# A change to a kernel

A Trainium2 kernel in Tile. Each change is traced through the code before it is run; then its result is given, and at the end why.

## The inputs

From the reference program:

~~~python
D_MODEL = 1024
BATCH = 1
SEQ = 256
DEPTH = 1
HEAD_DIM = 64
SB_HEADS = 8
SB_WIDTH = SB_HEADS * HEAD_DIM
RWKV_HEADS = 8
RWKV_WIDTH = RWKV_HEADS * HEAD_DIM
DECAY_RANK = 64
ICLR_RANK = 64
GATE_RANK = 128
RWKV_COLS = 3 * RWKV_WIDTH + DECAY_RANK + ICLR_RANK + GATE_RANK
IN_COLS = 3 * SB_WIDTH + RWKV_COLS + 2 * D_MODEL
PLE_DIM = 256
N_EXPERTS = 32
TOP_K = 4
EXPERT_HIDDEN = D_MODEL
SWIGLU_LIMIT = 7.0
SWIGLU_ALPHA = 1.702
Q_BLOCK = 128
MOE_BLOCK = 256
RMS_EPS = 1e-5
GN_EPS = 64e-5
kernel_name = "hybrid_stickbreak_rwkv7_moe_block"
_drawn_inputs = setup_inputs
def setup_inputs(seed: int = 0) -> dict:
    key = jax.random.key(seed)
    ks = jax.random.split(key, 32)
    L, D, E, F = DEPTH, D_MODEL, N_EXPERTS, EXPERT_HIDDEN
    nrm = lambda k, shape, s: jax.random.normal(k, shape, jnp.float32) * s
    return {
        "x": nrm(ks[0], (BATCH, SEQ, D), 1.0),
        "p": nrm(ks[1], (L, BATCH, SEQ, PLE_DIM), 1.0),
        "mix_norm_g": 1.0 + nrm(ks[2], (L, D), 0.02),
        "w_in": nrm(ks[3], (L, D, IN_COLS), D ** -0.5),
        "rwkv_mu": jax.random.uniform(ks[4], (L, RWKV_COLS), jnp.float32),
        "rwkv_w0": jax.random.uniform(ks[5], (L, RWKV_WIDTH), jnp.float32, -4.0, 1.0),
        "rwkv_w_up": nrm(ks[6], (L, DECAY_RANK, RWKV_WIDTH), 0.5 * DECAY_RANK ** -0.5),
        "rwkv_a0": nrm(ks[7], (L, RWKV_WIDTH), 0.1),
        "rwkv_a_up": nrm(ks[8], (L, ICLR_RANK, RWKV_WIDTH), ICLR_RANK ** -0.5),
        "rwkv_g_up": nrm(ks[9], (L, GATE_RANK, RWKV_WIDTH), GATE_RANK ** -0.5),
        "rwkv_k_k": 0.85 + nrm(ks[10], (L, RWKV_WIDTH), 0.05),
        "rwkv_k_a": 1.0 + nrm(ks[11], (L, RWKV_WIDTH), 0.05),
        "rwkv_r_k": nrm(ks[12], (L, RWKV_HEADS, HEAD_DIM), 0.1),
        "rwkv_lnx_w": 1.0 + nrm(ks[13], (L, RWKV_WIDTH), 0.02),
        "rwkv_lnx_b": nrm(ks[14], (L, RWKV_WIDTH), 0.01),
        "w_out_a": nrm(ks[15], (L, SB_WIDTH, D), SB_WIDTH ** -0.5),
        "w_out_b": nrm(ks[16], (L, RWKV_WIDTH, D), RWKV_WIDTH ** -0.5),
        "w_out": nrm(ks[17], (L, D, D), D ** -0.5),
        "ffn_norm_g": 1.0 + nrm(ks[18], (L, D), 0.02),
        "router_w": nrm(ks[19], (L, D, E), D ** -0.5),
        "router_b": nrm(ks[20], (L, E), 0.01),
        "exp_w1": nrm(ks[21], (L, E, D, 2 * F), D ** -0.5),
        "exp_b1": nrm(ks[22], (L, E, 2 * F), 0.01),
        "exp_w2": nrm(ks[23], (L, E, F, D), F ** -0.5),
        "exp_b2": nrm(ks[24], (L, E, D), 0.01),
        "ple_norm_g": 1.0 + nrm(ks[25], (L, D), 0.02),
        "ple_gate_w": nrm(ks[26], (L, D, D), D ** -0.5),
        "ple_proj_w": nrm(ks[27], (L, PLE_DIM, D), PLE_DIM ** -0.5),
        "final_norm_g": 1.0 + nrm(ks[28], (D,), 0.02),
    }
def setup_inputs(seed=0):
    import zlib
    import numpy as np
    out = dict(_drawn_inputs(seed))
    spreads = {}
    factors = {'rwkv_lnx_w': 2.733,
     'rwkv_lnx_b': 8.764,
     'exp_b1': 8.0,
     'exp_b2': 8.0,
     'ple_norm_g': 47.72,
     'final_norm_g': 7.513}
    for name, (base, spread) in spreads.items():
        noise = np.random.default_rng([zlib.crc32(name.encode()), seed]).standard_normal(out[name].shape)
        drawn = base * np.exp(spread * noise) if base else spread * noise
        out[name] = __import__('jax').numpy.asarray(drawn.astype(out[name].dtype))
    for name, factor in factors.items():
        out[name] = (out[name] * factor).astype(out[name].dtype)
    return out
~~~

## The kernel

This version passes the check below. Parts that the changes do not touch are left out, as marked.

~~~python
import math
from contextlib import ExitStack
import concourse.bass as bass
import concourse.tile as tile
from concourse import mybir
from concourse.bass import ds
from concourse._compat import with_exitstack
F32 = mybir.dt.float32
F32R = mybir.dt.float32r
I32 = mybir.dt.int32
U32 = mybir.dt.uint32
AF = mybir.ActivationFunctionType
OP = mybir.AluOpType
AX = mybir.AxisListType
PSUM = bass.MemoryType.PSUM
P = 128
D = 1024
KT = 8
S = 256
TB = 2
NE = 32
TOPK = 4
CAP = 64
# ... lines 24 to 40 left out
    dbg=None, stop=99,
):
    nc = tc.nc
    V, A, G, PE = nc.vector, nc.scalar, nc.gpsimd, nc.tensor
    if dbg is None:
        dbg = lambda name, ap_: None
# ... lines 47 to 50 left out
    cst = ctx.enter_context(tc.tile_pool(name="cst", bufs=1))
    stream = ctx.enter_context(tc.tile_pool(name="stream", bufs=2))
    small = ctx.enter_context(tc.tile_pool(name="small", bufs=2))
    def mm(o, l, r, start, stop):
        PE.matmul(o, l, r, start=start, stop=stop)
    pro = ExitStack()
    gpool = pro.enter_context(tc.tile_pool(name="gpool", bufs=1, side="right"))
    apB = pro.enter_context(tc.tile_pool(name="apB", bufs=1, side="right"))
    apool_cm = ExitStack()
    ap_ = apool_cm.enter_context(tc.tile_pool(name="apool", bufs=1))
    x_sb = ap_.tile([P, TB, D], F32, tag="AR", name="x_sb")
    xv = x.rearrange("(tb q) d -> q tb d", q=P)
    for tb in range(TB):
# ... lines 64 to 84 left out
    def load_piece(src, shape, pool=None):
        st = (pool or stream).tile([P, 2048], F32, tag="st", name="st", bufs=2)
        nc.sync.dma_start(st.rearrange("q (a b) -> q a b", b=shape[1]), src)
        return st
    def split_piece(st, shape, pool=None):
        wh = (pool or stream).tile([P, 2048], F32R, tag="wh", name="wh", bufs=1 if pool else 2)
        wl = (pool or stream).tile([P, 2048], F32R, tag="wl", name="wl", bufs=1 if pool else 2)
        A.activation(wh, st, AF.Copy)
        V.tensor_tensor(wl, st, wh.bitcast(F32), op=OP.subtract)
        return (wh.rearrange("q (a b) -> q a b", b=shape[1]),
                wl.rearrange("q (a b) -> q a b", b=shape[1]))
# ... lines 96 to 99 left out
    ident = cst.tile([P, P], F32, name="ident")
    V.tensor_scalar(ident, d0, 0.0, None, op0=OP.is_equal)
# ... lines 102 to 104 left out
    V.tensor_scalar(triu, d0, 0.0, None, op0=OP.is_gt)
    iota64 = cst.tile([P, 2, CAP], F32, name="iota64")
    G.iota(iota64, pattern=[[0, 2], [1, CAP]], base=1, channel_multiplier=0,
           allow_small_or_imprecise_dtypes=True)
    iota32 = cst.tile([P, NE], F32, name="iota32")
    G.iota(iota32, pattern=[[1, NE]], base=0, channel_multiplier=0,
           allow_small_or_imprecise_dtypes=True)
    i2 = cst.tile([P, CAP], F32, name="i2")
    V.tensor_tensor(i2, ident[:, 0:64], ident[:, 64:128], op=OP.add)
# ... lines 114 to 116 left out
    V.tensor_copy(identr, ident)
    tri_ge = ap_.tile([P, P], F32, tag="tri_ge", name="tri_ge")
    V.tensor_scalar(tri_ge, d0, 0.0, None, op0=OP.is_le)
# ... lines 120 to 126 left out
    V.tensor_tensor(rowi, rowi, coli, op=OP.bitwise_xor)
# ... lines 128 to 130 left out
    V.tensor_scalar(blk, xg, 64.0, None, op0=OP.is_lt)
    ltm = ap_.tile([P, P], F32, tag="e6", name="ltm")
    V.tensor_scalar(ltm, d0, 0.0, None, op0=OP.is_lt)
    V.tensor_tensor(xg, xg, ltm, op=OP.mult)
# ... lines 135 to 139 left out
    V.tensor_tensor(lvl, lvl, ident.unsqueeze(1).to_broadcast([P, 7, P]), op=OP.add)
# ... lines 141 to 144 left out
    V.tensor_scalar(hge, hsel, 0.0, None, op0=OP.is_ge)
    V.scalar_tensor_tensor(hsel, hsel, 64.0, hge, op0=OP.is_lt, op1=OP.mult)
    pps_cm = ExitStack()
    pps = pps_cm.enter_context(tc.tile_pool(name="pps", bufs=2, space=PSUM))
    def bank(tag, bufs):
        return pps.tile([P, 512], F32, tag=tag, name=tag, bufs=bufs)
    def rstd_of(ss, n, scale, eps, tag):
        ms = small.tile([P, n], F32, tag=tag + "m", name=tag + "m")
        V.tensor_scalar(ms, ss, scale, eps, op0=OP.mult, op1=OP.add)
# ... lines 154 to 156 left out
    def norm_T(src, junk, gcols, hH, hL, tag):
        ss = small.tile([P, TB], F32, tag="nss", name="nss")
        for tb in range(TB):
            A.activation(junk[tb], src[:, tb, :], AF.Square, accum_out=ss[:, tb:tb + 1])
        rs = rstd_of(ss, TB, 1.0 / D, RMS_EPS, "n")
        for tb in range(TB):
            if tb == 0:
                V.tensor_scalar(junk[tb], src[:, tb, :], rs[:, tb:tb + 1], None, op0=OP.mult)
            else:
                A.activation(junk[tb], src[:, tb, :], AF.Copy, scale=rs[:, tb:tb + 1])
        for k2 in range(4):
            ps = bank(tag, 2)
            for i in range(2):
                for tb in range(TB):
                    kt = 2 * k2 + i
                    PE.transpose(ps[:, i * 256 + tb * 128:i * 256 + (tb + 1) * 128],
                                 junk[tb][:, kt * P:(kt + 1) * P], ident)
# ... lines 174 to 181 left out
    PE.transpose(psp[:, 0:NROW], prow, ident[0:NROW, 0:NROW])
# ... lines 183 to 186 left out
    V.tensor_scalar(omu, col("mu", 0, 14), -1.0, 1.0, op0=OP.mult, op1=OP.add)
    oka = ap_.tile([P, 4], F32, tag="oka", name="oka")
    V.tensor_scalar(oka, col("ka", 0, 4), -1.0, 1.0, op0=OP.mult, op1=OP.add)
    def z_T(w, ps):
        wh, wl = w
        for i in range(2):
            o = ps[:, i * 256:(i + 1) * 256]
            cs = slice(i * P, (i + 1) * P)
            for kt in range(KT):
                mm(o, wh[:, kt, cs], hTH[:, kt, :], kt == 0, False)
                mm(o, wh[:, kt, cs], hTL[:, kt, :], False, False)
                mm(o, wl[:, kt, cs], hTH[:, kt, :], False, kt == KT - 1)
                if kt % 4 == 3:
                    yield 0
    def z_tok(w, ps, lH, lL):
        wh, wl = w
        for tb in range(TB):
            o = ps[:, tb * 256:(tb + 1) * 256]
            ts_ = slice(tb * P, (tb + 1) * P)
            for kt in range(KT):
                mm(o, lH[:, kt, ts_], wh[:, kt, :], kt == 0, False)
                mm(o, lL[:, kt, ts_], wh[:, kt, :], False, False)
                mm(o, lH[:, kt, ts_], wl[:, kt, :], False, kt == KT - 1)
                if kt % 4 == 3:
                    yield 0
    def run(gen):
        for _ in gen:
            pass
    def e4(tag):
        return ap_.tile([P, 4, S], F32, tag=tag, name="t_" + tag)
    def flat(t):
        return t.rearrange("q a b -> q (a b)")
    def lerp(ps, dst, m):
        for i in range(2):
# ... lines 221 to 223 left out
            V.scalar_tensor_tensor(dst[:, i, 1:S], pv[:, 0:S - 1], mu, dst[:, i, 1:S],
                                   op0=OP.mult, op1=OP.add)
# ... lines 226 to 232 left out
    def load_next():
        if pos[0] < len(plan):
            k, c = plan[pos[0]]
            pos[0] += 1
            if k in "ab":
                src, sh = (wav if k == "a" else wbv)[:, :, c * 512:(c + 1) * 512], (4, 512)
            elif k == "o":
                src, sh = wov[:, :, c * 256:(c + 1) * 256], (8, 256)
            else:
                src, sh = w_in_v[:, :, c * 256:(c + 1) * 256], (8, 256)
            st_q.append((load_piece(src, sh), sh))
    def split_next():
        if pos[1] < len(plan):
            pos[1] += 1
            st, sh = st_q.pop(0)
            wq.append(split_piece(st, sh))
            load_next()
    def next_w():
        pos[2] += 1
        while pos[1] < min(pos[2] + 1, len(plan)):
            split_next()
        return wq.pop(0)
    for _ in range(2):
        load_next()
    dbg("@norm", None)
    hTH = ap_.tile([P, KT, S], F32R, tag="hTH", name="hTH")
    hTL = ap_.tile([P, KT, S], F32R, tag="hTL", name="hTL")
    junk = [ap_.tile([P, D], F32, tag=f"e{tb + 1}", name="junk") for tb in range(TB)]
# ... lines 261 to 267 left out
    lo = ap_.tile([P, 2, S], F32, tag="e8", name="lo")
    ps = bank("z", 2)
# ... lines 270 to 276 left out
        ps = bank("z", 2)
# ... lines 278 to 280 left out
    sg = e4("e4")
    a_t = e4("e5")
    g_t = e4("e6")
    for which in range(3):
        for c in range(2):
            ps = bank("r", 2)
            for i in range(2):
                j = 2 * c + i
                o = ps[:, i * 256:(i + 1) * 256]
                cs = slice(j * P, (j + 1) * P)
                if which == 0:
                    mm(o, wua[0:64, cs], lo[0:64, 0, :], True, True)
                elif which == 1:
                    mm(o, wua[64:128, cs], lo[64:128, 0, :], True, True)
                else:
                    mm(o, gup[:, cs], lo[:, 1, :], True, True)
            for i in range(2):
                j = 2 * c + i
                o = ps[:, i * 256:(i + 1) * 256]
                if which == 0:
                    A.activation(sg[:, j, :], o, AF.Sigmoid, bias=col("w0", j))
# ... lines 302 to 310 left out
    sg8 = sg.rearrange("q j (b t) -> q (j b) t", t=P)
    Ls8 = Ls.rearrange("q j (b t) -> q (j b) t", t=P)
    for u in range(8):
        V.tensor_tensor_scan(Ls8[:, u, :], ones, sg8[:, u, :], 0.0, OP.mult, OP.add)
# ... lines 315 to 317 left out
    V.tensor_tensor(sg, Lm, sg, op=OP.subtract)
    svx = small.tile([P, 4], F32, tag="svx", name="svx")
    V.tensor_tensor(svx, Lm[:, :, P - 1], Ls[:, :, P + 63], op=OP.add)
# ... lines 321 to 327 left out
    A.activation(Dp, sg, AF.Exp, scale=-CDEC)
    dbg("@kk", None)
    pss = bank("r", 2)
    for tb in range(TB):
# ... lines 332 to 338 left out
    def bcast_heads(src, ps2, tag, bufs):
        pst = bank(tag, bufs)
        for tb in range(TB):
            PE.transpose(pst[0:8, tb * P:(tb + 1) * P], src[:, tb * 8:tb * 8 + 8], ident)
        sT = small.tile([8, S], F32, tag="sT", name="sT", bufs=1)
        V.tensor_copy(sT, pst[0:8, 0:S])
# ... lines 345 to 350 left out
        ps = bank("z", 2)
# ... lines 352 to 367 left out
    for c in range(2):
        psv.append(bank("z", 2))
        run(z_T(next_w(), psv[c]))
    dbg("@elem", None)
    V.tensor_tensor(kp, kp, k_t, op=OP.mult)
    AR = ap_.tile([P, 4, 2, S], F32, tag="AR", name="AR")
    V.scalar_tensor_tensor(AR[:, :, 0, :], kkn, -1.0, Dp, op0=OP.mult, op1=OP.mult)
    V.tensor_tensor(a_t, kkn, a_t, op=OP.mult)
    V.tensor_tensor(AR[:, :, 1, :], r_t, Dk, op=OP.mult)
    V.tensor_tensor(a_t, a_t, Di, op=OP.mult)
    Bt = a_t
    Kt = Di
    V.tensor_tensor(Kt, kp, Di, op=OP.mult)
# ... lines 381 to 387 left out
    yaH = apB.tile([P, 4, S], F32R, tag="yaH", name="yaH")
    yaL = apB.tile([P, 4, S], F32R, tag="yaL", name="yaL")
    def rwkv_chain():
        gram = {}
        MT, T, TT, X = {}, {}, {}, {}
        for tb in range(TB):
            dbg(f"@gram{tb}", None)
            MT[tb] = ap_.tile([P, 8, P], F32R, tag=("e7", "e14")[tb], name="MT")
            for h in range(8):
                j, pp = divmod(h, 2)
                rows = slice(pp * 64, pp * 64 + 64)
                cs = slice(tb * P, (tb + 1) * P)
                ps = bank("t", 4)
                rhs = AR[rows, j, :, cs]
                mm(ps[:, 0:256], Bt[rows, j, cs], rhs, True, True)
                mm(ps[:, 256:512], Kt[rows, j, cs], rhs, True, True)
                gm = gpool.tile([P, 4, P], F32, tag=f"gm{tb}_{h}", name=f"gm{tb}_{h}")
# ... lines 405 to 407 left out
                G.tensor_tensor(MT[tb][:, h, :], gm[:, 0, :], ident, op=OP.add)
# ... lines 409 to 412 left out
        for tb in range(TB):
            ps = bank("t", 4)
            for j in range(4):
                PE.transpose(ps[:, j * P:(j + 1) * P], v_t[:, j, tb * P:(tb + 1) * P], ident)
# ... lines 417 to 430 left out
        for j in range(4):
            V.scalar_tensor_tensor(bv[:, j, :], bv[:, j, :], col("lb", j), g_t[:, j, :],
                                   op0=OP.add, op1=OP.mult)
# ... lines 434 to 436 left out
        for i, src in enumerate((Bt, Kt)):
            ps = bank("t", 4)
            for j in range(4):
                PE.transpose(ps[:, j * P:(j + 1) * P], src[:, j, 0:P], ident)
            A.activation(bktok[:, i, :], ps, AF.Copy)
            yield 0
        for tb in range(TB):
# ... lines 444 to 447 left out
        for l in range(7):
# ... lines 449 to 453 left out
            for tb, hf in groups:
                hs = slice(hf * 4, hf * 4 + 4)
# ... lines 456 to 462 left out
            for tb, hf in groups:
                hs = slice(hf * 4, hf * 4 + 4)
# ... lines 465 to 485 left out
        YT = ap_.tile([P, 4, S], F32, tag="e7", name="YT")
        for tb in range(TB):
            dbg(f"@solve{tb}", None)
            def hc(h):
                return slice(h * 64, (h + 1) * 64)
# ... lines 491 to 494 left out
            else:
                for j in range(4):
                    mm(psR[:, j * P:(j + 1) * P], AR[:, j, 0, P:S], S1[:, j, :], True, False)
# ... lines 498 to 507 left out
            for it in range(NREF):
# ... lines 509 to 512 left out
                V.tensor_tensor(sr[:, 0, :], ps, sd[:, 0, :], op=OP.add)
# ... lines 514 to 518 left out
                V.tensor_tensor(Un, ps, Uf, op=OP.add)
                Uf = Un
                yield 1
            if tb == 0:
                ps = bank("t", 4)
                for j in range(4):
                    js = slice(j * P, (j + 1) * P)
# ... lines 526 to 531 left out
            for j in range(4):
                o = ps[:, j * P:(j + 1) * P]
                if tb == 1:
                    mm(o, S1[:, j, :], AR[:, j, 1, P:S], True, False)
# ... lines 536 to 546 left out
        for c in range(2):
# ... lines 548 to 550 left out
            V.scalar_tensor_tensor(flat(yc[:, 2 * c:2 * c + 2, :]), ps, -1.0 / 64, yv,
                                   op0=OP.mult, op1=OP.add)
# ... lines 553 to 555 left out
        for tb in range(TB):
# ... lines 557 to 560 left out
        V.tensor_scalar(vv, pss[:, 0:16], 1.0 / 64, GN_EPS, op0=OP.mult, op1=OP.add)
        rv = small.tile([P, 16], F32, tag="invk", name="rv")
        G.tensor_tensor(rv, vv, nhalf, op=OP.pow)
        V.tensor_tensor(yc, yc, g_t, op=OP.mult)
        yield 3
        ybH = ap_.tile([P, 4, S], F32R, tag="e9", name="ybH")
        ybL = ap_.tile([P, 4, S], F32R, tag="e13", name="ybL")
# ... lines 568 to 571 left out
        for c in range(2):
            ycv = flat(yc[:, 2 * c:2 * c + 2, :])
            V.tensor_tensor(ycv, ycv, psb[c], op=OP.mult)
            V.tensor_tensor(ycv, ycv, flat(bv[:, 2 * c:2 * c + 2, :]), op=OP.add)
# ... lines 576 to 581 left out
    def gate_chunk(key):
        ps = bank("z", 2)
# ... lines 584 to 587 left out
        gt = gpool.tile([P, 2, S], F32, tag=f"gate{i}" if i < 4 else f"gm0_{i - 4}", name=f"gate{i}")
        gates[key] = gt
        A.activation(flat(gt), ps, AF.Sigmoid)
    def att_pair(j, qc, kc, vc):
        ji = j % 2
        dbg(f"@att{j}", None)
        z = ap_.tile([P, 2, 384], F32, tag="az", name="az", bufs=1)
        t = ap_.tile([P, 2, 384], F32, tag="at", name="at", bufs=1)
        for pp in range(2):
            rows = slice(pp * 64, pp * 64 + 64)
            ps = bank("r", 2)
            mm(ps[:, 0:256], kc[rows, ji, 0:P], qc[rows, ji, :], True, True)
            mm(ps[:, 256:384], kc[rows, ji, P:S], qc[rows, ji, P:S], True, True)
# ... lines 601 to 604 left out
        V.scalar_tensor_tensor(t, z, 0.0, t, op0=OP.max, op1=OP.add)
# ... lines 606 to 610 left out
        for pp in range(2):
            ps = bank("r", 2)
            mm(ps[:, 0:P], tri_ge, t[:, pp, 0:P], True, True)
            mm(ps[:, P:S], tri_ge, t[:, pp, P:S], True, False)
            mm(ps[:, P:S], ones, t[:, pp, S:384], False, True)
            mm(ps[:, S:384], tri_ge, t[:, pp, S:384], True, True)
# ... lines 617 to 623 left out
        ps = bank("r", 2)
        for pp in range(2):
            o = ps[pp * 64:pp * 64 + 64, :]
            vs = slice((2 * ji + pp) * 64, (2 * ji + pp + 1) * 64)
            mm(o[:, 0:P], vc[:, 0, vs], z[:, pp, 0:P], True, True)
            mm(o[:, P:S], vc[:, 0, vs], z[:, pp, P:S], True, False)
            mm(o[:, P:S], vc[:, 1, vs], z[:, pp, S:384], False, True)
        A.activation(yaH[:, j, :], ps[:, 0:S], AF.Copy)
        V.tensor_tensor(yaL[:, j, :], ps[:, 0:S], yaH[:, j, :].bitcast(F32), op=OP.subtract)
    def qkv(c, box):
        for i in range(3):
            dbg("@qkv", None)
            ps = bank("z", 2)
            t = ap_.tile([P, 2, S], F32, tag=f"qkv{i}", name=f"qkv{i}", bufs=1)
# ... lines 638 to 644 left out
            box.append(t)
# ... lines 646 to 649 left out
    def mix(main, fill):
        for n in main:
            yield 0
            for _ in range(n):
# ... lines 654 to 656 left out
    def outproj(key, yH, yL):
        for c in range(2):
            dbg("@oproj", None)
            wh, wl = next_w()
            for c2 in range(2):
                ps = bank("z", 2)
                for i in range(2):
                    o = ps[:, i * 256:(i + 1) * 256]
                    cs = slice((2 * c2 + i) * P, (2 * c2 + i + 1) * P)
                    for j in range(4):
                        mm(o, wh[:, j, cs], yH[:, j, :], j == 0, False)
                        mm(o, wh[:, j, cs], yL[:, j, :], False, False)
                        mm(o, wl[:, j, cs], yH[:, j, :], False, j == 3)
# ... lines 670 to 691 left out
            yield n
    fill = fill_gen()
    for n in rwkv_chain():
        for _ in range(n):
            next(fill, None)
    run(fill)
    run(outproj("b", *yb))
    dbg("@merge", None)
    apool_cm.close()
    ex = ctx.enter_context(tc.tile_pool(name="ex", bufs=1, reuse_waits="tile"))
    acc = ex.tile([P, TB, D], F32, name="acc")
    for tb in range(TB):
        nc.sync.dma_start(acc[:, tb, :], xv[:, tb, :])
    gB = ex.tile([P, D], F32, tag="y", name="gB", bufs=3)
    nc.sync.dma_start(gB, ffn_norm_g[0:1, :].partition_broadcast(P))
    rb = ex.tile([P, NE], F32, name="rb")
    nc.sync.dma_start(rb, router_b[0:1, :].partition_broadcast(P))
# ... lines 709 to 714 stand in the diff
        V.tensor_tensor(ga, ga, gb, op=OP.add)
        mH.append(gpool.tile([P, 2, S], F32R, tag=f"gm1_{2 * c}", name=f"mH{c}"))
        mL.append(gpool.tile([P, 2, S], F32R, tag=f"gm1_{2 * c + 1}", name=f"mL{c}"))
        A.activation(mH[c], ga, AF.Copy)
        V.tensor_tensor(mL[c], ga, mH[c].bitcast(F32), op=OP.subtract)
    dbg("@wout", None)
    xT = ex.tile([P, KT, S], F32, tag="gu", name="xT")
    xg = [ex.tile([P, D], F32, tag="y", name="xg", bufs=3) for _ in range(TB)]
    ss4 = small.tile([P, TB, 4], F32, tag="ss4", name="ss4")
    lgp = bank("r", 2)
    def after(c):
        pst = bank("t", 4)
        for i in range(2):
            for tb in range(TB):
                PE.transpose(pst[:, i * 256 + tb * P:i * 256 + (tb + 1) * P],
                             acc[:, tb, (2 * c + i) * P:(2 * c + i + 1) * P], ident)
        A.activation(flat(xT[:, 2 * c:2 * c + 2, :]), pst, AF.Copy)
    for c in range(4):
        ps = bank("z", 2)
        cs = slice(c * 256, (c + 1) * 256)
        wh, wl = next_w()
        for tb in range(TB):
            o = ps[:, tb * 256:(tb + 1) * 256]
            ts_ = slice(tb * P, (tb + 1) * P)
            for kt in range(KT):
                lH, lL = mH[kt // 2][:, kt % 2, ts_], mL[kt // 2][:, kt % 2, ts_]
                mm(o, lH, wh[:, kt, :], kt == 0, False)
                mm(o, lL, wh[:, kt, :], False, False)
                mm(o, lH, wl[:, kt, :], False, kt == KT - 1)
        V.tensor_tensor(acc[:, :, cs], acc[:, :, cs], ps.rearrange("q (a b) -> q a b", b=256), op=OP.add)
        for tb in range(TB):
            sqj = ex.tile([P, 256], F32, tag="sqj", name="sqj")
            A.activation(sqj, acc[:, tb, cs], AF.Square, accum_out=ss4[:, tb, c:c + 1])
            G.tensor_tensor(xg[tb][:, cs], acc[:, tb, cs], gB[:, cs], op=OP.mult)
        if c > 0:
            after(c - 1)
    after(3)
    dbg("x1", acc)
    dbg("@route", None)
    ss = small.tile([P, TB], F32, tag="nss", name="ss2")
    V.tensor_reduce(ss, ss4, axis=AX.X, op=OP.add)
    rs = rstd_of(ss, TB, 1.0 / D, RMS_EPS, "n")
    for tb in range(TB):
        for kt in range(KT):
            mm(lgp[:, tb * NE:(tb + 1) * NE], xT[:, kt, tb * P:(tb + 1) * P], rw[:, kt, :], kt == 0, kt == KT - 1)
    lg = ex.tile([P, TB, NE], F32, name="lg")
    mx = ex.tile([P, TB, 8], F32, name="mx")
    ix = ex.tile([P, TB, 8], U32, name="ix")
    for tb in range(TB):
        V.scalar_tensor_tensor(lg[:, tb, :], lgp[:, tb * NE:(tb + 1) * NE], rs[:, tb:tb + 1], rb,
                               op0=OP.mult, op1=OP.add)
# ... lines 766 to 773 left out
    oh = ex.tile([P, TB * TOPK, NE], F32, name="oh")
    V.tensor_tensor(oh, iota32.unsqueeze(1).to_broadcast([P, TB * TOPK, NE]),
                    ixf.rearrange("q b k -> q (b k)").unsqueeze(2).to_broadcast([P, TB * TOPK, NE]),
                    op=OP.is_equal)
    mask = ex.tile([P, TB, NE], F32, name="mask")
    V.tensor_reduce(mask, oh.rearrange("q (b k) e -> q b e k", k=TOPK), axis=AX.X, op=OP.add)
    rkp = bank("r", 2)
    mm(rkp[:, 0:NE], triu, mask[:, 0, :], True, True)
    mm(rkp[:, NE:2 * NE], triu, mask[:, 1, :], True, False)
    mm(rkp[:, NE:2 * NE], ones, mask[:, 0, :], False, True)
    mm(rkp[:, 2 * NE:3 * NE], ones, mask[:, 0, :], True, False)
    mm(rkp[:, 2 * NE:3 * NE], ones, mask[:, 1, :], False, True)
    slot = ex.tile([P, TB, NE], F32, name="slot")
    V.scalar_tensor_tensor(slot, rkp[:, 0:2 * NE].rearrange("q (b e) -> q b e", e=NE), 1.0, mask,
                           op0=OP.add, op1=OP.mult)
    gsum = small.tile([P, TB], F32, tag="gsum", name="gsum")
    V.tensor_reduce(gsum, gt, axis=AX.X, op=OP.add)
    V.reciprocal(gsum, gsum)
    V.tensor_tensor(gt, gt, gsum.unsqueeze(2).to_broadcast([P, TB, TOPK]), op=OP.mult)
    V.tensor_tensor(oh, oh, gt.rearrange("q b k -> q (b k)").unsqueeze(2).to_broadcast([P, TB * TOPK, NE]),
                    op=OP.mult)
    Wg = ex.tile([P, TB, NE], F32, name="Wg")
    V.tensor_reduce(Wg, oh.rearrange("q (b k) e -> q b e k", k=TOPK), axis=AX.X, op=OP.add)
    dbg("Wg", Wg)
    cnt = small.tile([P, 1], F32, tag="cnt", name="cnt")
    V.tensor_reduce(cnt, rkp[:, 2 * NE:3 * NE], axis=AX.X, op=OP.max)
    cnti = small.tile([P, 1], I32, tag="cnti", name="cnti")
    V.tensor_copy(cnti, cnt)
# ... lines 802 to 871 stand in the diff
            G.tensor_scalar(p2[:, tb, :], i64, slot[:, tb, e:e + 1], Wg[:, tb, e:e + 1],
                            op0=OP.is_equal, op1=OP.mult)
        p_t[e] = (p1, p2)
# ... lines 875 to 881 stand in the diff
        for i, hf in enumerate((hfH, hfL)):
            for tb in range(TB):
                mm(ps[:, (kt % 4) * P + i * 64:(kt % 4) * P + i * 64 + 64], hf[:, tb, kt * P:(kt + 1) * P],
                   p_t[e][0][:, tb, :], tb == 0, tb == 1)
    def gather_out(e, k2):
        A.activation(flat(xp_t[e][:, 4 * k2:4 * k2 + 4, :]), xs_t[e], AF.Copy)
    def scat_T(e):
        dbg("@prep", None)
        ps = pp_t[e] = xbank("m", 2)
# ... lines 891 to 897 stand in the diff
        if hh == 0:
            ps = ps_t["gu", e, n] = xbank("gu", 2)
            rows = slice(64 * (n // 2), 64 * (n // 2) + 64)
            mm(ps, ohb[rows, e:e + 1].to_broadcast([64, P]), b1s[rows, (n % 2) * 512:(n % 2 + 1) * 512],
               True, False)
        ps = ps_t["gu", e, n]
        for k in range(4):
            kt = 4 * hh + k
            mm(ps, xp_t[e][:, kt, :], wh[:, k, :], False, False)
            mm(ps, xp_t[e][:, kt, :], wl[:, k, :], False, kt == 7)
    def m1_out(e, n):
        if n == 0:
            gu_t[e] = ex.tile([P, 2, D], F32, tag="gu", name="gu")
        A.activation(gu_t[e][:, :, n * 256:(n + 1) * 256],
                     ps_t.pop(("gu", e, n)).rearrange("q (f two) -> q two f", two=2), AF.Copy)
    def tr(e, n):
        dbg("@tr", None)
        if n == 0:
            gt_t[e] = (xbank("gT"), xbank("uT"))
        for i in range(2):
            for f in (2 * n, 2 * n + 1):
                mm(gt_t[e][i][:, f * 64:(f + 1) * 64], gu_t[e][:, i, f * P:(f + 1) * P], i2, True, True)
# ... lines 920 to 928 stand in the diff
        A.activation(sg_, gs, AF.Sigmoid, scale=1.702)
        G.tensor_tensor(gs, gs, sg_, op=OP.mult)
# ... lines 931 to 937 stand in the diff
        V.tensor_tensor(hp[:, :, 64:P], u3, hp[:, :, 0:64].bitcast(F32), op=OP.subtract)
    def m2(e, n, hh, wh, wl):
        dbg("@m2", None)
        if hh == 0:
            ps_t["y"] = xbank("y", 1)
        for k in range(4):
            kt = 4 * hh + k
            mm(ps_t["y"], hp_t[e][:, kt, :], wh[:, k, :], kt == 0, False)
            mm(ps_t["y"], hp_t[e][:, kt, :], wl[:, k, :], False, kt == 7)
    def m2_out(e, n):
        if n == 0:
            y_t[e] = ex.tile([P, D], F32, tag="y", name="y", bufs=3)
        A.activation(y_t[e][:, n * 512:(n + 1) * 512], ps_t["y"], AF.Copy)
    def scatter(e, u):
        dbg("@sc", None)
        n, tb = divmod(u, 2)
        ps = ps_t["sc"] = xbank("sc")
        cs = slice(n * 512, (n + 1) * 512)
        for i, ee in enumerate((e - 1, e)):
            mm(ps, pt_t[ee][:, tb * P:(tb + 1) * P], y_t[ee][:, cs], i == 0, i == 1)
    def scatter_out(e, u):
        n, tb = divmod(u, 2)
        cs = slice(n * 512, (n + 1) * 512)
        V.tensor_tensor(acc[:, tb, cs], acc[:, tb, cs], ps_t["sc"], op=OP.add)
    def nexts(g):
        return lambda: next(g, None)
    ms = ExitStack()
    ms.enter_context(tc.manual_schedule())
    onehots(0)
    for kt in range(8):
        gather(0, kt)
        if kt % 4 == 3:
# ... lines 970 to 991 stand in the diff
            for kt in range(KT):
                ps = xbank("gu", 2)
# ... lines 994 to 1005 stand in the diff
                    st = ex.tile([P, 2, 512], F32, tag="gu", name="ow")
                    nc.sync.dma_start(st, exp_w1[0, ds(ei, 1), qq * 256:(qq + 1) * 256, cs].rearrange(
                        "o (kt q) f -> q (o kt) f", q=P))
                    for tb in range(TB):
                        for k in range(2):
# ... lines 1011 to 1020 stand in the diff
                    V.tensor_scalar(gs[:, 256:512], g2[:, 1, :], 7.0, -7.0, op0=OP.min, op1=OP.max)
                    V.scalar_tensor_tensor(gs[:, 0:256], gs[:, 256:512], 1.0, gs[:, 0:256],
                                           op0=OP.add, op1=OP.mult)
                    ps = xbank("m", 2)
                    for f in range(2):
                        PE.transpose(ps[:, f * P:(f + 1) * P], gs[:, f * P:(f + 1) * P], ident)
                    V.tensor_copy(hT[n // 2][:, 2 * (n % 2):2 * (n % 2) + 2, tb * P:(tb + 1) * P],
                                  ps[:, 0:256].rearrange("q (a b) -> q a b", b=P))
            for n in range(2):
                cs = slice(n * 512, (n + 1) * 512)
                pss = [xbank("gu", 2) for _ in range(TB)]
                for qq in range(4):
                    st = ex.tile([P, 2, 512], F32, tag="gu", name="ow2")
                    nc.sync.dma_start(st, exp_w2[0, ds(ei, 1), qq * 256:(qq + 1) * 256, cs].rearrange(
                        "o (kt q) f -> q (o kt) f", q=P))
                    for tb in range(TB):
                        for k in range(2):
                            mm(pss[tb], hT[qq // 2][:, 2 * (qq % 2) + k, tb * P:(tb + 1) * P], st[:, k, :],
                               qq == 0 and k == 0, qq == 3 and k == 1)
                for tb in range(TB):
                    V.scalar_tensor_tensor(acc[:, tb, cs], pss[tb], wcol[:, tb:tb + 1], acc[:, tb, cs],
                                           op0=OP.mult, op1=OP.add)
    first = {}
    for i, (k, e, n, hh) in enumerate(seq):
        first.setdefault((k, e), i)
        first[k, e, n, hh] = i
    pre, post = {}, {}
    def due(d, i, fn, *a):
        d.setdefault(i, []).append((fn, a))
    NP = first["pg", 0]
    for e in range(NE):
        b = first["w1", e]
        if e + 1 < NE:
            due(pre, b, onehots, e + 1)
            for kt in range(8):
                due(post, b + kt, gather, e + 1, kt)
            due(pre, b + 4, gather_out, e + 1, 0)
            due(pre, b + 8, gather_out, e + 1, 1)
            c = b + 7 if e == 0 else b + 9
            due(post, c, scat_T, e + 1)
            due(pre, c + 1, scat_out, e + 1)
        for n in range(4):
            c = first["w1", e, n, 1]
            due(pre, c + 1, m1_out, e, n)
            due(post, c + 1, tr, e, n)
        g = swiglu(e)
        c = first["w1", e, 3, 1]
        for i in range(5):
            due(post, c + (1 + i // 2 if e + 1 == NE else 1 + i if e == 0 else SWL + i), nexts(g))
        for n in range(2):
            due(pre, first["w2", e, n, 1] + 1, m2_out, e, n)
        if e % 2 == 1:
            c = first["w2", e, 1, 1] + 1
            for u in range(4):
# ... lines 1075 to 1080 stand in the diff
            with tc.If(over > CAP):
                overflow()
        for fn, a in pre.pop(i, []):
            fn(*a)
        if i < NP:
            issue_splits(i + NW)
            k, e, n, hh = seq[i]
            (m1 if k == "w1" else m2)(e, n, hh, *spq.pop(seq[i]))
        for fn, a in post.pop(i, []):
            fn(*a)
    assert not pre and not post
# ... lines 1092 to 1109 stand in the diff
            for kt in range(2):
                mm(ps, pT[:, kt, tb * P:(tb + 1) * P], pw[:, kt, n * 512:(n + 1) * 512], kt == 0, kt == 1)
            A.activation(pp_[:, tb, n * 512:(n + 1) * 512], ps, AF.Copy)
    fB = ex.tile([P, D], F32, tag="y", name="fB", bufs=3)
# ... lines 1114 to 1121 stand in the diff
    rs = rstd_of(ss, TB, 1.0 / D, RMS_EPS, "n")
    V.tensor_scalar(hn[0], acc[:, 0, :], rs[:, 0:1], None, op0=OP.mult)
    A.activation(hn[1], acc[:, 1, :], AF.Copy, scale=rs[:, 1:2])
    gcols = col("ple", 0, 8)
    for k2 in range(4):
        ps = xbank("gu", 2)
        for i in range(2):
            for tb in range(TB):
                kt = 2 * k2 + i
                PE.transpose(ps[:, i * 256 + tb * P:i * 256 + (tb + 1) * P],
                             hn[tb][:, kt * P:(kt + 1) * P], ident)
        for i in range(2):
            kt = 2 * k2 + i
            pv = ps[:, i * 256:(i + 1) * 256]
            A.activation(hpH[kt // 4][:, kt % 4, :], pv, AF.Copy, scale=gcols[:, kt:kt + 1])
            V.scalar_tensor_tensor(hpL[kt // 4][:, kt % 4, :], pv, gcols[:, kt:kt + 1],
                                   hpH[kt // 4][:, kt % 4, :].bitcast(F32), op0=OP.mult, op1=OP.subtract)
    dbg("@pleg", None)
    ss4 = small.tile([P, TB, 2], F32, tag="ss4", name="ss5")
    for n in range(2):
        pss = [xbank(t) for t in ("gT", "uT")]
        cs = slice(n * 512, (n + 1) * 512)
        for hh in range(2):
            issue_splits(NP + 2 * n + hh + NW)
            wh, wl = spq.pop(("pg", 0, n, hh))
            for tb in range(TB):
                ts_ = slice(tb * P, (tb + 1) * P)
                for k in range(4):
                    mm(pss[tb], hpH[hh][:, k, ts_], wh[:, k, :], hh == 0 and k == 0, False)
# ... lines 1151 to 1161 stand in the diff
    V.tensor_reduce(ss, ss4, axis=AX.X, op=OP.add)
    rs = rstd_of(ss, TB, 1.0 / D, RMS_EPS, "n")
    ov = out.rearrange("(tb q) d -> q tb d", q=P)
    for tb in range(TB):
        for n in range(2):
            cs = slice(n * 512, (n + 1) * 512)
            V.scalar_tensor_tensor(acc[:, tb, cs], acc[:, tb, cs], rs[:, tb:tb + 1], fB[:, cs],
                                   op0=OP.mult, op1=OP.mult)
            (nc.sync if n == 0 else A).dma_start(ov[:, tb, cs], acc[:, tb, cs])
_INS = ["x", "p", "mix_norm_g", "w_in", "rwkv_mu", "rwkv_w0", "rwkv_w_up", "rwkv_a0", "rwkv_a_up",
        "rwkv_g_up", "rwkv_k_k", "rwkv_k_a", "rwkv_r_k", "rwkv_lnx_w", "rwkv_lnx_b",
        "w_out_a", "w_out_b", "w_out", "ffn_norm_g", "router_w", "router_b",
        "exp_w1", "exp_b1", "exp_w2", "exp_b2", "ple_norm_g", "ple_gate_w", "ple_proj_w",
        "final_norm_g"]
_OUTS = [((1, 256, 1024), "float32")]
def kernel(**inputs):
    import numpy as _np
# ... lines 1179 to 1184 left out
    for name in _INS:
        a = _np.ascontiguousarray(inputs[name])
        arrays[f"in_{name}_dram"] = a
        args.append(nc.dram_tensor(f"in_{name}_dram", a.shape, _mybir.dt.from_np(a.dtype),
                                   kind="ExternalInput").ap())
    for i, (shape, dtype) in enumerate(_OUTS):
        dt = _mybir.dt.from_np(_np.dtype(dtype))
        args.append(nc.dram_tensor(f"out_{i}_dram", shape, dt, kind="ExternalOutput").ap())
# ... lines 1193 to 1196 left out
~~~

## The check

Each version is built for the chip and then run in the instruction-level simulator with its race detector on. The run must end, and the outputs must be finite and agree with the reference within bounds. A version can fail by a data race, a semaphore race, a deadlock, NaN or inf, wrong values, a read of memory that it has not written, or a refusal by the build. The simulator fills memory that was never written with NaN and refuses most reads of bytes that still belong to an earlier tile. Tile gives a tile its slot at its first write; tiles of one tag take their slots in the order in which the code first writes them, while other ready work may be reordered; a deadlock over slots is found when the kernel is built.

## Change 1, to the kernel above

~~~diff
--- before.py
+++ after.py
@@ -709,6 +709,38 @@
     rw = ex.tile([P, KT, NE], F32, name="rw")
     nc.sync.dma_start(rw, router_w[0].rearrange("(kt q) e -> q kt e", q=P))
     V.tensor_tensor(rw, rw, col("ffn", 0, 8).unsqueeze(2).to_broadcast([P, KT, NE]), op=OP.mult)
+    st2 = ctx.enter_context(tc.tile_pool(name="st2", bufs=1, reuse_waits="tile"))
+    w1v = exp_w1[0].rearrange("e (kt q) f -> e q kt f", q=P)
+    w2v = exp_w2[0].rearrange("e (kt q) f -> e q kt f", q=P)
+    gwv = ple_gate_w[0].rearrange("(kt q) c -> q kt c", q=P)
+    seq = []
+    for e in range(NE + 1):
+        w1p = [("w1", e, n, hh) for n in range(4) for hh in range(2)] if e < NE else []
+        w2p = [("w2", e - 1, n, hh) for n in range(2) for hh in range(2)] if e > 0 else []
+        seq += w1p[:6] + w2p[:2] + w1p[6:] + w2p[2:] if e < NE - 1 else w1p + w2p
+    seq += [("pg", 0, n, h) for n in range(2) for h in range(2)]
+    ldq, spq, ptr = [], {}, [0, 0]
+    NST = 8
+    NW = 3
+    def issue_loads(upto):
+        while ptr[0] < min(upto, len(seq)):
+            i = ptr[0]
+            ptr[0] += 1
+            k, e, n, hh = seq[i]
+            src = {"w1": w1v[e], "w2": w2v[e], "pg": gwv}[k][:, hh * 4:hh * 4 + 4, n * 512:(n + 1) * 512]
+            if i % NST < 2:
+                ldq.append(load_piece(src, (4, 512)))
+            else:
+                st = st2.tile([P, 2048], F32, tag="st2", name="st2", bufs=NST - 2)
+                nc.sync.dma_start(st.rearrange("q (a b) -> q a b", b=512), src)
+                ldq.append(st)
+    def issue_splits(upto):
+        while ptr[1] < min(upto, len(seq)):
+            i = ptr[1]
+            ptr[1] += 1
+            spq[seq[i]] = split_piece(ldq.pop(0), (4, 512), st2 if i % 3 == 2 else None)
+            issue_loads(i + 1 + NST)
+    issue_loads(NST)
     mH, mL = [], []
     for c in range(4):
         ga, gb = gates["a", c], gates["b", c]
@@ -802,70 +834,39 @@
     over = nc.values_load(cnti[0:1, 0:1], min_val=0, max_val=S)
     wov_g = ex.tile([P, TB, NE], F32, name="wov_g")
     V.scalar_tensor_tensor(wov_g, slot, float(CAP), Wg, op0=OP.is_gt, op1=OP.mult)
-    hfH = ex.tile([P, TB, D], F32R, tag="hfH", name="hfH")
-    hfL = ex.tile([P, TB, D], F32R, tag="hfL", name="hfL")
+    pro.close()
+    eb = ctx.enter_context(tc.tile_pool(name="eb", bufs=1, side="right", reuse_waits="tile"))
+    hfH = eb.tile([P, TB, D], F32R, tag="hfH", name="hfH")
+    hfL = eb.tile([P, TB, D], F32R, tag="hfL", name="hfL")
     for tb in range(TB):
         A.activation(hfH[:, tb, :], xg[tb], AF.Copy, scale=rs[:, tb:tb + 1])
         V.scalar_tensor_tensor(hfL[:, tb, :], xg[tb], rs[:, tb:tb + 1], hfH[:, tb, :].bitcast(F32),
                                op0=OP.mult, op1=OP.subtract)
     dbg("hf", hfH)
     pps_cm.close()
-    pro.close()
     if stop <= 2:
         return
     dbg("@setup", None)
-    st2 = ctx.enter_context(tc.tile_pool(name="st2", bufs=1, side="right", reuse_waits="tile"))
     xps = ctx.enter_context(tc.tile_pool(name="xps", bufs=1, space=PSUM, reuse_waits="tile"))
     def xbank(tag, bufs=1):
         return xps.tile([P, 512], F32, tag=tag, name=tag, bufs=bufs)
     b1f = ex.tile([P, D], F32, tag="gu", name="b1f")
     for i in range(4):
         nc.sync.dma_start(b1f[32 * i:32 * i + 32, :], exp_b1[0][:, (i // 2) * D:(i // 2 + 1) * D])
-    b1s = ex.tile([P, D], F32R, name="b1s")
+    b1s = eb.tile([P, D], F32R, name="b1s")
     A.activation(b1s, b1f, AF.Copy)
     for i in (32, 96):
         V.tensor_tensor(b1s[i:i + 32, :], b1f[i:i + 32, :], b1s[i:i + 32, :].bitcast(F32), op=OP.subtract)
-    ohb = ex.tile([P, NE], F32R, name="ohb")
+    ohb = eb.tile([P, NE], F32R, name="ohb")
     for i in range(4):
         V.tensor_scalar(ohb[32 * i:32 * i + 32, :], i2[32 * i:32 * i + 32, 32 * (i % 2):32 * (i % 2) + 32], 0.5,
                         None, op0=OP.mult)
-    w1v = exp_w1[0].rearrange("e (kt q) f -> e q kt f", q=P)
-    w2v = exp_w2[0].rearrange("e (kt q) f -> e q kt f", q=P)
-    gwv = ple_gate_w[0].rearrange("(kt q) c -> q kt c", q=P)
-    seq = []
-    for e in range(NE + 1):
-        w1p = [("w1", e, n, hh) for n in range(4) for hh in range(2)] if e < NE else []
-        w2p = [("w2", e - 1, n, hh) for n in range(2) for hh in range(2)] if e > 0 else []
-        seq += w1p[:6] + w2p[:2] + w1p[6:] + w2p[2:] if e < NE - 1 else w1p + w2p
-    seq += [("pg", 0, n, h) for n in range(2) for h in range(2)]
-    ldq, spq, ptr = [], {}, [0, 0]
-    NST = 8
-    NW = 3
-    def issue_loads(upto):
-        while ptr[0] < min(upto, len(seq)):
-            i = ptr[0]
-            ptr[0] += 1
-            k, e, n, hh = seq[i]
-            src = {"w1": w1v[e], "w2": w2v[e], "pg": gwv}[k][:, hh * 4:hh * 4 + 4, n * 512:(n + 1) * 512]
-            if i % NST < 2:
-                ldq.append(load_piece(src, (4, 512)))
-            else:
-                st = st2.tile([P, 2048], F32, tag="st2", name="st2", bufs=NST - 2)
-                nc.sync.dma_start(st.rearrange("q (a b) -> q a b", b=512), src)
-                ldq.append(st)
-    def issue_splits(upto):
-        while ptr[1] < min(upto, len(seq)):
-            i = ptr[1]
-            ptr[1] += 1
-            spq[seq[i]] = split_piece(ldq.pop(0), (4, 512), st2 if i % 3 == 2 else None)
-            issue_loads(i + 1 + NST)
-    issue_loads(NST)
     p_t, xp_t, xs_t, pp_t, pt_t, gu_t, gt_t, hp_t, y_t, ps_t = ({} for _ in range(10))
     i64 = iota64.rearrange("q a b -> q (a b)")
     def onehots(e):
         dbg("@prep", None)
-        p1 = ex.tile([P, TB, CAP], F32R, tag="p1", name="p1", bufs=2)
-        p2 = ex.tile([P, TB, P], F32, tag="p2", name="p2", bufs=2)
+        p1 = eb.tile([P, TB, CAP], F32R, tag="p1", name="p1", bufs=2)
+        p2 = eb.tile([P, TB, P], F32, tag="p2", name="p2", bufs=2)
         for tb in range(TB):
             G.tensor_scalar(p1[:, tb, :], iota64[:, 0, :], slot[:, tb, e:e + 1], None, op0=OP.is_equal)
         for tb in range(TB):
@@ -875,7 +876,7 @@
     def gather(e, kt):
         dbg("@prep", None)
         if kt == 0:
-            xp_t[e] = ex.tile([P, KT, P], F32R, tag="xp", name="xp", bufs=2)
+            xp_t[e] = eb.tile([P, KT, P], F32R, tag="xp", name="xp", bufs=2)
         if kt % 4 == 0:
             xs_t[e] = xbank("m", 2)
         ps = xs_t[e]
@@ -891,7 +892,7 @@
         for tb in range(TB):
             PE.transpose(ps[:, tb * P:(tb + 1) * P], p_t[e][1][:, tb, :], ident)
     def scat_out(e):
-        pt_t[e] = ex.tile([P, S], F32, tag="pt", name="pt", bufs=4)
+        pt_t[e] = eb.tile([P, S], F32, tag="pt", name="pt", bufs=4)
         A.activation(pt_t[e], pp_t[e][:, 0:S], AF.Copy)
     def m1(e, n, hh, wh, wl):
         dbg("@m1", None)
@@ -920,9 +921,9 @@
     def swiglu(e):
         dbg("@sw", None)
         gp, up = gt_t.pop(e)
-        gs = ex.tile([P, 512], F32, tag="gs", name="gs")
-        us = ex.tile([P, 512], F32, tag="us", name="us")
-        sg_ = ex.tile([P, 512], F32, tag="sg", name="sg_")
+        gs = eb.tile([P, 512], F32, tag="gs", name="gs")
+        us = eb.tile([P, 512], F32, tag="us", name="us")
+        sg_ = eb.tile([P, 512], F32, tag="sg", name="sg_")
         V.tensor_scalar(gs, gp, 7.0, None, op0=OP.min)
         V.tensor_scalar(us, up, 7.0, -7.0, op0=OP.min, op1=OP.max)
         yield
@@ -931,7 +932,7 @@
         yield
         V.scalar_tensor_tensor(us, us, 1.0, gs, op0=OP.add, op1=OP.mult)
         yield
-        hp = hp_t[e] = ex.tile([P, KT, P], F32R, tag="hp", name="hp", bufs=2)
+        hp = hp_t[e] = eb.tile([P, KT, P], F32R, tag="hp", name="hp", bufs=2)
         u3 = us.rearrange("q (a b) -> q a b", b=64)
         A.activation(hp[:, :, 0:64], u3, AF.Copy)
         yield
@@ -970,22 +971,25 @@
             gather_out(0, kt // 4)
     scat_T(0)
     scat_out(0)
-    b2s = ex.tile([NE, D], F32, tag="y", name="b2s", bufs=3)
-    nc.sync.dma_start(b2s, exp_b2[0])
-    wgT = ex.tile([NE, S], F32, name="wgT")
-    ps = xbank("m", 2)
-    for tb in range(TB):
-        PE.transpose(ps[0:NE, tb * P:(tb + 1) * P], Wg[:, tb, :], ident)
-    V.tensor_copy(wgT, ps[0:NE, 0:S])
-    for tb in range(TB):
-        for n in range(2):
-            cs = slice(n * 512, (n + 1) * 512)
-            ps = xbank("sc")
-            mm(ps, wgT[:, tb * P:(tb + 1) * P], b2s[:, cs], True, True)
-            V.tensor_tensor(acc[:, tb, cs], acc[:, tb, cs], ps, op=OP.add)
+    def b2_load():
+        dbg("@b2", None)
+        b2_t["b2"] = ex.tile([NE, D], F32, tag="y", name="b2s", bufs=3)
+        nc.sync.dma_start(b2_t["b2"], exp_b2[0])
+        ps = ps_t["sc"] = xbank("sc")
+        for tb in range(TB):
+            PE.transpose(ps[0:NE, tb * P:(tb + 1) * P], Wg[:, tb, :], ident)
+    def b2_gates():
+        b2_t["g"] = eb.tile([NE, S], F32, name="wgT")
+        V.tensor_copy(b2_t["g"], ps_t["sc"][0:NE, 0:S])
+    def b2(u):
+        dbg("@b2", None)
+        n, tb = divmod(u, 2)
+        ps = ps_t["sc"] = xbank("sc")
+        mm(ps, b2_t["g"][:, tb * P:(tb + 1) * P], b2_t["b2"][:, n * 512:(n + 1) * 512], True, True)
+    b2_t = {}
     def overflow():
         dbg("@ovf", None)
-        hfT = [ex.tile([P, 4, S], F32, tag="hp", name="hfT", bufs=2) for _ in range(2)]
+        hfT = [eb.tile([P, 4, S], F32, tag="hp", name="hfT", bufs=2) for _ in range(2)]
         for tb in range(TB):
             hf = ex.tile([P, D], F32, tag="gu", name="hf")
             V.tensor_tensor(hf, hfH[:, tb, :].bitcast(F32), hfL[:, tb, :].bitcast(F32), op=OP.add)
@@ -994,12 +998,12 @@
                 PE.transpose(ps[:, 0:P], hf[:, kt * P:(kt + 1) * P], ident)
                 V.tensor_copy(hfT[kt // 4][:, kt % 4, tb * P:(tb + 1) * P], ps[:, 0:P])
         with tc.For_i(0, NE, 1) as ei:
-            hT = [ex.tile([P, 4, S], F32, tag=t, name="hT", bufs=n) for t, n in (("y", 3), ("xp", 2))]
+            hT = [q.tile([P, 4, S], F32, tag=t, name="hT", bufs=n) for q, t, n in ((ex, "y", 3), (eb, "xp", 2))]
             wcol = small.tile([P, TB], F32, tag="wcol", name="wcol", bufs=1)
             V.tensor_copy(wcol, wov_g[:, :, ds(ei, 1)].rearrange("q b o -> q (b o)"))
             for n in range(4):
                 cs = slice(n * 512, (n + 1) * 512)
-                bb = ex.tile([P, 512], F32, tag="us", name="bb")
+                bb = eb.tile([P, 512], F32, tag="us", name="bb")
                 nc.sync.dma_start(bb, exp_b1[0, ds(ei, 1), cs].partition_broadcast(P))
                 pss = [xbank("gu", 2) for _ in range(TB)]
                 for qq in range(4):
@@ -1011,10 +1015,10 @@
                             mm(pss[tb], hfT[qq // 2][:, 2 * (qq % 2) + k, tb * P:(tb + 1) * P], st[:, k, :],
                                qq == 0 and k == 0, qq == 3 and k == 1)
                 for tb in range(TB):
-                    gu = ex.tile([P, 512], F32, tag="sg", name="ogu")
+                    gu = eb.tile([P, 512], F32, tag="sg", name="ogu")
                     V.tensor_tensor(gu, pss[tb], bb, op=OP.add)
                     g2 = gu.rearrange("q (f two) -> q two f", two=2)
-                    gs = ex.tile([P, 512], F32, tag="gs", name="ogs")
+                    gs = eb.tile([P, 512], F32, tag="gs", name="ogs")
                     V.tensor_scalar(gs[:, 0:256], g2[:, 0, :], 7.0, None, op0=OP.min)
                     A.activation(gs[:, 256:512], gs[:, 0:256], AF.Sigmoid, scale=1.702)
                     V.tensor_tensor(gs[:, 0:256], gs[:, 0:256], gs[:, 256:512], op=OP.mult)
@@ -1075,6 +1079,12 @@
                 i = c + 2 * u if e < NE - 1 else c + u
                 due(post, i, scatter, e, u)
                 due(pre, i + 1, scatter_out, e, u)
+    c = first["w1", 1]
+    due(post, c, b2_load)
+    due(pre, c + 1, b2_gates)
+    for u in range(4):
+        due(post, c + 1 + 2 * u, b2, u)
+        due(pre, c + 2 + 2 * u, scatter_out, 0, u)
     issue_splits(NW - 1)
     for i in range(NP + 6):
         if i == first.get(("w1", OVF_AT)):
@@ -1092,18 +1102,18 @@
     ms.close()
     dbg("x2", acc)
     dbg("@ple", None)
-    psb_ = ex.tile([P, TB, 256], F32, tag="gs", name="psb_")
+    psb_ = eb.tile([P, TB, 256], F32, tag="gs", name="psb_")
     nc.sync.dma_start(psb_, p.rearrange("(tb q) c -> q tb c", q=P))
-    pw = ex.tile([P, 2, D], F32, tag="hfL", name="pw")
+    pw = eb.tile([P, 2, D], F32, tag="hfL", name="pw")
     nc.sync.dma_start(pw, ple_proj_w[0].rearrange("(kt q) d -> q kt d", q=P))
-    pT = ex.tile([P, 2, S], F32, tag="sg", name="pT")
+    pT = eb.tile([P, 2, S], F32, tag="sg", name="pT")
     ps = xbank("m", 2)
     for kt in range(2):
         for tb in range(TB):
             PE.transpose(ps[:, kt * 256 + tb * P:kt * 256 + (tb + 1) * P],
                          psb_[:, tb, kt * P:(kt + 1) * P], ident)
     V.tensor_copy(flat(pT), ps)
-    pp_ = ex.tile([P, TB, D], F32, tag="hfH", name="pp_")
+    pp_ = eb.tile([P, TB, D], F32, tag="hfH", name="pp_")
     for tb in range(TB):
         for n in range(2):
             ps = xbank("m", 2)
@@ -1114,8 +1124,8 @@
     nc.sync.dma_start(fB, final_norm_g.unsqueeze(0).partition_broadcast(P))
     dbg("@plen", None)
     hn = [ex.tile([P, D], F32, tag="y", name="hn", bufs=3) for _ in range(TB)]
-    hpH = [ex.tile([P, 4, S], F32R, tag="xp", name="hpH", bufs=2) for _ in range(2)]
-    hpL = [ex.tile([P, 4, S], F32R, tag="hp", name="hpL", bufs=2) for _ in range(2)]
+    hpH = [eb.tile([P, 4, S], F32R, tag="xp", name="hpH", bufs=2) for _ in range(2)]
+    hpL = [eb.tile([P, 4, S], F32R, tag="hp", name="hpL", bufs=2) for _ in range(2)]
     ss = small.tile([P, TB], F32, tag="nss", name="ss3")
     for tb in range(TB):
         A.activation(hn[tb], acc[:, tb, :], AF.Square, accum_out=ss[:, tb:tb + 1])
@@ -1151,11 +1161,11 @@
                     mm(pss[tb], hpL[hh][:, k, ts_], wh[:, k, :], False, False)
                     mm(pss[tb], hpH[hh][:, k, ts_], wl[:, k, :], False, hh == 1 and k == 3)
         for tb in range(TB):
-            sg_ = ex.tile([P, 512], F32, tag=("gs", "sg")[tb], name="psg")
+            sg_ = eb.tile([P, 512], F32, tag=("gs", "sg")[tb], name="psg")
             A.activation(sg_, pss[tb], AF.Sigmoid)
             V.tensor_tensor(sg_, sg_, pp_[:, tb, cs], op=OP.mult)
             V.tensor_tensor(acc[:, tb, cs], acc[:, tb, cs], sg_, op=OP.add)
-            us = ex.tile([P, 512], F32, tag="us", name="psq")
+            us = eb.tile([P, 512], F32, tag="us", name="psq")
             A.activation(us, acc[:, tb, cs], AF.Square, accum_out=ss4[:, tb, n:n + 1])
     dbg("@fin", None)
     ss = small.tile([P, TB], F32, tag="nss", name="ss6")
~~~

### Trace

1. The diff, hunk by hunk.
 - After `rw`: `st2` (six `st2` buffers, plus `wh`/`wl` with one each) now opens on the left side. `seq`, `issue_loads`, `issue_splits` and `issue_loads(NST)` move ahead of the merge and the `@wout` loop.
 - At routing: `pro.close()` moves ahead of `hfH`. A right-side pool `eb` takes `hfH`, `hfL`, `b1s`, `ohb`, `p1`, `p2`, `xp`, `pt`, `gs`, `us`, `sg`, `hp` and `wgT`.
 - The b2 bias becomes `b2_load`, `b2_gates` and `b2(u)`, scheduled from `first["w1", 1]` and using bank `sc` and `scatter_out(0, u)`.
 - In overflow and the `@ple` tail: tags follow their tiles from `ex` to `eb`.

2. The two lifetimes around `pro.close()`. `hfH` in `eb` may reuse bytes of `gpool`, where `mH`, `mL` and the gates lie. Their last code readers are the `@wout` matmuls and the merge, all ahead of the close. `xg` and `gB` are in `ex`, so `hfH` reads nothing from the closed pool. Tile generates the semaphores that order new writes behind those readers. No early overwrite follows from the printed lines.

3. The b2 pieces: who writes what is read? `b2_t = {}` runs before any scheduled call. `c = first["w1", 1]`; `b2_load` runs in post at `c` and writes `b2_t["b2"]` and `ps_t["sc"]`. `b2_gates` runs in pre at `c + 1` and copies `ps_t["sc"][0:NE, 0:S]`, exactly the 32 by 256 region that two transposes wrote. `b2(0)` runs in post at `c + 1`, and `scatter_out(0, 0)` in pre at `c + 2`. The last pair is `b2(3)` at `c + 7` and its addition at `c + 8`. Each `sc` bank is drained one step before its successor.
   The first real scatter is for odd `e` = 1, after `first["w2", 1, 1, 1] + 1`. Expert 1's w2 pieces follow expert 2's first six w1 pieces, so scatter begins well past `c + 8`. The `ps_t["sc"]` key is not overwritten in between.

4. Does `b2s` fit in tag `y` with three buffers? `xg` holds two and `gB` one until routing ends, then `b2s`, `y_t[0]` and `y_t[1]` follow. In `seq`, expert 1's six w1 pieces come first, then two w2 pieces of expert 0, so `y_t[0]` is first written at about `c + 9`, after `b2s`. The order in code is consistent with the slots, and `b2s` is last read at `c + 7`.

5. Now the shared tag `st` in `stream`, with `bufs=2`. `issue_loads` has `if i % NST < 2: ldq.append(load_piece(src, (4, 512)))`, so pieces 0 and 1 take tag `st`. The merge's projection weights take the same tag through `st_q.append((load_piece(src, sh), sh))`. Are all projection loads issued before `issue_loads(NST)`?

6. Count with N = `len(plan)`. The prologue is `for _ in range(2): load_next()`, so `pos[0]` = 2.
   First `next_w`: `pos[2]` = 1 and the loop runs until `pos[1]` = 2; each `split_next` also loads one, so `pos[0]` = 4. In a middle trip, after k calls, `pos[1]` = k + 1 and `pos[0]` = k + 3.
   The `@wout` loop calls `next_w()` four times. Before it, k = N − 4, so `pos[1]` = N − 3 and `pos[0]` = N − 1. Loaded are pieces 0 to N − 2; split are 0 to N − 4. Pieces N − 3 and N − 2 sit in the two `st` slots. Piece N − 1, the last quarter of `w_out`, is not yet loaded. Lines 226 to 232 and 670 to 691 are left out; an extra `split_next` there could alter the count, but the printed users give this one.

7. The order of first writes to tag `st` is then: N − 3, N − 2, expert piece 0, expert piece 1, projection N − 1, expert piece 8. In the old code `issue_loads(NST)` stood after the whole `@wout` loop, so N − 1 preceded expert piece 0.

8. Slots by hand.
   - `@wout` c = 0: `next_w` splits N − 3, which frees one slot, and expert piece 0 takes it. The same call runs `load_next` for N − 1, which comes behind expert pieces 0 and 1 in tag order.
   - c = 1: the split of N − 2 frees the other slot, and expert piece 1 takes it. Both slots now hold expert pieces.
   - c = 2: `next_w` has `pos[2]` = N − 1 and must split N − 1. Its load needs expert piece 0 or 1 to be released.

9. Could an expert piece be released ahead of that? Their only readers are `A.activation(wh, st, AF.Copy)` and the subtraction, inside `split_piece`, called from `issue_splits(NW - 1)` far below. Since 0 % 3 and 1 % 3 are not 2, both use `stream` tags `wh` and `wl`, whose first writes come in code order: N − 1's `wh` precedes expert piece 0's `wh`. So expert 0's split waits on N − 1's split, which waits on N − 1's load, which waits on a slot that expert 0's split frees. The circle is closed. Reordering other ready work cannot break it, because both links are same-tag orders.

10. Could another route save it? The six pieces with `i % NST` from 2 to 7 go to `st2` and add no link. `reuse_waits="tile"` stands on `st2`, `ex`, `eb` and `xps`, not on `stream`. The w_out product of N − 1 also feeds `acc`, routing and everything beyond, so the expert phase cannot run around it.

11. Remaining places. The sum of `ex`, `st2` and `gpool` on both sides cannot be formed, since the left-out lines hold parts of it. The tail's tags match their new pool `eb` (`hfL` for `pw` and `hfH` for `pp_`, each 8 KiB per partition). No operand changes engine or memory illegally: `b2_gates` reads PSUM with VectorE, and the Trainium skill's PSUM page bars GpSimd and DMA from it, not VectorE.

12. Weighing: the cycle over `st` and `wh` rests on printed counts and holds on every schedule, and would be met at build. A refusal for space is merely possible. The forecast is a deadlock over slots, with the hidden plan lines as the main uncertainty.

Verdict before the run: it deadlocks (chance of passing: 14 in 100).

### Result

The version deadlocked.

~~~text
DeadlockException: Deadlock detected!
Tile st_2791 (needed by I-2792, InstDMACopy from kernel.py::87) is waiting for a slot of tag 'st' (without tag= or offset=, a tile's tag is its name) of pool 'stream' (bufs=2); all of that tag's slots are held by st_2745, st_2747.
Tile b1f_3138 (needed by I-3139, InstDMACopy from kernel.py::855) is waiting for a slot of tag 'gu' of pool 'ex' (bufs=1); all of that tag's slots are held by xT_2781.
If the tiles on a line above must be live at the same time, raise bufs= for their tag or give some of them another tag.
  line 1203, in kernel: with _tile.TileContext(nc) as tc:
~~~

## Trying a fix

Steps 8 and 9 found this: st_2791 is projection piece N − 1, and the holders st_2745 and st_2747 are expert pieces 0 and 1. b1f_3138 behind xT_2781 is a consequence. A repair must keep expert loads off tag 'st' until `@wout` has issued its loads.

~~~diff
--- before.py
+++ after.py
@@ -729,5 +729,5 @@
             k, e, n, hh = seq[i]
             src = {"w1": w1v[e], "w2": w2v[e], "pg": gwv}[k][:, hh * 4:hh * 4 + 4, n * 512:(n + 1) * 512]
-            if i % NST < 2:
+            if i % NST >= NST - 2:
                 ldq.append(load_piece(src, (4, 512)))
             else:
@@ -741,5 +741,5 @@
             spq[seq[i]] = split_piece(ldq.pop(0), (4, 512), st2 if i % 3 == 2 else None)
             issue_loads(i + 1 + NST)
-    issue_loads(NST)
+    issue_loads(NST - 2)
     mH, mL = [], []
     for c in range(4):
@@ -782,4 +782,5 @@
             after(c - 1)
     after(3)
+    issue_loads(NST)
     dbg("x1", acc)
     dbg("@route", None)
~~~

Expert pieces 0 to 5 now fill the six `st2` buffers ahead of `@wout`; pieces 6 and 7 take tag `st` only after the last projection load. Load i + 8 still reuses the buffer class of piece i, and `ldq` keeps its order. No tile grows. The main risk is a fault that the deadlock hid, in the moved b2 pieces or in the hidden overflow position. Chance of passing: 82 in 100.

The patched version passed the check.

The run confirms that the slot cycle is gone and that no second fault shows in this check; the patched version was not run on a chip. The patch cures the fault. It gives up part of the prefetch: six of the eight opening loads stay ahead of `@wout`. Naming st_2791 as piece N − 1 rested on a count over left-out lines. The try's sentence that a repair must keep expert loads off tag `st` is too strict: by the same count, one expert load there ahead of the loop, or both with a third `st` buffer if space allows, would also leave N − 1 a slot.

## Why change 1 failed

The deciding rule, from the check's own text, is that tiles of one tag are first written in code order. With two slots in `st`, a later projection piece therefore cannot overtake earlier expert pieces. The kernel before the change was protected because `issue_loads(NST)` stood behind the whole `@wout` loop, where no projection load was left to wait.

On a chip. The build stops while the instructions are being ordered, so no program exists and nothing reaches a chip.

The trace in hindsight. The forecast was right. Steps 6 to 9 decided it.

Step 3, "Each `sc` bank is drained one step before its successor", fails for the first: `b2_gates` (pre) and `b2(0)` (post) share `c + 1`, still in that order. Step 4, "at about `c + 9`", is `c + 8`: the second w2 piece is at `c + 7` and `m2_out` is one later. Also "`gB` one until routing ends": its last read is the multiply in the `@wout` loop. None touches the finding.

Step 6 rested on the left-out plan and on there being no extra split, so "rests on printed counts" in step 12 claims too much. The message settles that doubt. Its names count tiles and instructions together: from `st_2745`, eight loads and the merge's four trips lead to `xT_2781`, and `st_2791` is then the load in the first `next_w` of the `@wout` loop. After an extra split that no later `next_w` had made up for, that call would have had nothing left to load.

To carry over. When a prefetch is moved ahead of a loop that still allocates from the same tag, list that tag's first writes in code order and check that the loop's own loads still find a slot while the early tiles wait for readers that cannot run before the loop's last load.
